# A change to a kernel

A Trainium2 kernel in raw Bass. Each change is traced through the code before it is run; then its result is given, and at the end why.

## The inputs

From the reference program:

~~~python
D_MODEL = 2048
BATCH = 1
SEQ = 512
DEPTH = 1
HEAD_DIM = 128
HEADS_PER_GROUP = 4
ATTN_GROUPS = ((128, 1), (512, 4), (2048, 16))
N_ATTN_HEADS = HEADS_PER_GROUP * len(ATTN_GROUPS)
ATTN_OUT_WIDTH = HEADS_PER_GROUP * HEAD_DIM
HQ = N_ATTN_HEADS * HEAD_DIM
SSM_WIDTH = D_MODEL // 2
SSM_GROUP = 16
SSM_GROUPS = SSM_WIDTH // SSM_GROUP
SSM_STATE = 64
D_FF = -(-8 * D_MODEL // (3 * 256)) * 256
IN_SIZES = (HQ, HQ, HQ, SSM_WIDTH, D_MODEL, D_MODEL)
IN_WIDTH = sum(IN_SIZES)
IN_SPLITS = tuple(int(i) for i in np.cumsum(IN_SIZES)[:-1])
EPS = 1e-6
DT_MIN = 1e-3
DT_MAX = 1e-1
kernel_name = 'hybrid_dilated_attn_s5_gated'
_drawn_inputs = setup_inputs
def setup_inputs(seed: int = 0) -> dict:
    key = jax.random.key(seed)
    ks = jax.random.split(key, 24)
    def nrm(k, shape, scale):
        return jax.random.normal(k, shape, jnp.float32) * scale
    def gain(k, n):
        return 1.0 + 0.02 * jax.random.normal(k, (DEPTH, n), jnp.float32)
    g, p, c = SSM_GROUPS, SSM_STATE, SSM_GROUP
    return {
        'x': nrm(ks[0], (BATCH, SEQ, D_MODEL), 1.0),
        'norm_mix_pre': gain(ks[1], D_MODEL),
        'w_in': nrm(ks[2], (DEPTH, D_MODEL, IN_WIDTH), D_MODEL ** -0.5),
        'w_attn_up': nrm(ks[3], (DEPTH, ATTN_OUT_WIDTH, D_MODEL), ATTN_OUT_WIDTH ** -0.5),
        'ssm_a_re': -0.5 + 0.01 * jax.random.normal(ks[4], (DEPTH, g, p), jnp.float32),
        'ssm_a_im': jnp.pi * jnp.arange(p, dtype=jnp.float32)[None, None, :] + 0.01 * jax.random.normal(ks[5], (DEPTH, g, p), jnp.float32),
        'ssm_log_dt': jax.random.uniform(ks[6], (DEPTH, g), jnp.float32, math.log(DT_MIN), math.log(DT_MAX)),
        'ssm_b_re': nrm(ks[7], (DEPTH, g, p, c), (2 * c) ** -0.5),
        'ssm_b_im': nrm(ks[8], (DEPTH, g, p, c), (2 * c) ** -0.5),
        'ssm_c_re': nrm(ks[9], (DEPTH, g, c, p), (2 * p) ** -0.5 * 4.0),
        'ssm_c_im': nrm(ks[10], (DEPTH, g, c, p), (2 * p) ** -0.5 * 4.0),
        'ssm_d': nrm(ks[11], (DEPTH, SSM_WIDTH), 1.0),
        'w_glu_v': nrm(ks[12], (DEPTH, SSM_WIDTH, D_MODEL), SSM_WIDTH ** -0.5),
        'w_glu_g': nrm(ks[13], (DEPTH, SSM_WIDTH, D_MODEL), SSM_WIDTH ** -0.5),
        'w_out': nrm(ks[14], (DEPTH, D_MODEL, D_MODEL), D_MODEL ** -0.5),
        'norm_mix_post': gain(ks[15], D_MODEL),
        'norm_ffn_pre': gain(ks[16], D_MODEL),
        'w_ffn_gate': nrm(ks[17], (DEPTH, D_MODEL, D_FF), D_MODEL ** -0.5),
        'w_ffn_up': nrm(ks[18], (DEPTH, D_MODEL, D_FF), D_MODEL ** -0.5),
        'w_ffn_down': nrm(ks[19], (DEPTH, D_FF, D_MODEL), D_FF ** -0.5),
        'norm_ffn_post': gain(ks[20], D_MODEL),
    }
def setup_inputs(seed=0):
    import zlib
    import numpy as np
    out = dict(_drawn_inputs(seed))
    spreads = {}
    factors = {'ssm_a_re': 8.0, 'norm_mix_post': 3.352, 'norm_ffn_pre': 3.499, 'norm_ffn_post': 4.975}
    for name, (base, spread) in spreads.items():
        noise = np.random.default_rng([zlib.crc32(name.encode()), seed]).standard_normal(out[name].shape)
        drawn = base * np.exp(spread * noise) if base else spread * noise
        out[name] = __import__('jax').numpy.asarray(drawn.astype(out[name].dtype))
    for name, factor in factors.items():
        out[name] = (out[name] * factor).astype(out[name].dtype)
    return out
~~~

## The kernel

This version passes the check below. Parts that the changes do not touch are left out, as marked.

~~~python
from contextlib import ExitStack
import math
import concourse.bass as bass
from concourse import mybir
F32 = mybir.dt.float32
F32R = mybir.dt.float32r
ALU = mybir.AluOpType
ACT = mybir.ActivationFunctionType
AX = mybir.AxisListType.X
P = 128
SEQ = 512
D = 2048
CLS = SEQ // P
KT = D // P
EPS = 1e-6
HEADS = 4
GROUPS = 3
HQ = HEADS * GROUPS * P
# ... lines 19 to 22 left out
CH = 16
HG = SSM // CH // 2
NST = 64
L = 8
NCH = SEQ // L
OCT = 8
OG = HG // OCT
KPAD = (2 * L - 1) * CH
# ... lines 31 to 40 left out
N_QKV = GROUPS * 12
B_U = 0
B_QKV = (16, 16 + N_QKV)
B_G0 = B_QKV[1] + N_QKV
B_AU = B_G0 + 8
B_Y0 = B_AU + 8
B_WO = B_Y0 + 4 * 8
B_FF = B_WO + 32
B_DN = B_FF + 16
MIX_UNITS = 2 * 7
# ... lines 51 to 56 stand in the diff
F0 = 4
GELU_AT = ((), (), (0, 1), (2, 3), (4, 5), (6, 7), (), ())
MRG_RUNS = ((0, 2), (2, 4), (4, 8), (8, 12), (12, 14), (14, 16))
def group(b, gh, e):
    return 16 * (b // 2) + 8 * gh + OG * (b % 2) + e
def slope(head):
    return 2.0 ** (-8.0 * (head + 1) / (HEADS * GROUPS))
def build(nc, A, out):
    ctx = ExitStack()
    with ctx:
        def sem(name):
            return ctx.enter_context(nc.semaphore(name))
# ... lines 69 to 72 left out
        a_hi, a_lo = (a_both[:, i, :, :] for i in range(2))
        raw = at_kb("raw", 64, [P, 4, 1024])
        w_hi = at_kb("w_hi", 80, [P, 2, 1024], F32R)
        w_lo = at_kb("w_lo", 88, [P, 2, 1024], F32R)
# ... lines 77 to 89 left out
        q_t = at_kb("q_t", 99, [P, GROUPS, 2, SEQ])
        k_t = at_kb("k_t", 111, [P, GROUPS, 2, SEQ])
        v_t = at_kb("v_t", 123, [P, GROUPS, CLS, 2 * P])
# ... lines 93 to 135 left out
        raw_b = at_kb("raw_b", 100, [P, 4, 1024])
# ... lines 137 to 161 left out
        mix_raw_b = at_kb("mix_raw_b", 191.75, [P, 4, 1024])
        mix_hi_b = at_kb("mix_hi_b", 161, [P, 2, 1024], F32R)
        mix_lo_b = at_kb("mix_lo_b", 169, [P, 2, 1024], F32R)
# ... lines 165 to 174 left out
        k1, k2 = slice(0, KT // 2), slice(KT // 2, KT)
        class Units:
            def __init__(self, first, g0, slot0, used, used_b, raws, hi, lo, t_sum, p1, u2, q, sums_hi, sums_lo,
                         sums_both):
                self.first, self.g0, self.slot0, self.used, self.used_b = first, g0, slot0, used, used_b
                self.raws, self.hi, self.lo, self.t_sum, self.p1, self.u2, self.q = raws, hi, lo, t_sum, p1, u2, q
                self.x_hi, self.x_lo = ([x[:, k1, quad[0]], *sums, x[:, k1, quad[1]], x[:, k2, quad[0]],
                                         x[:, k2, quad[1]]] for x, sums in ((a_hi, sums_hi), (a_lo, sums_lo)))
                self.x_both = {1: [sums_both[0][:, k] for k in range(KT // 2)],
                               3: [sums_both[2][:, k] for k in range(KT // 2)],
                               6: [a_both[:, :, KT // 2 + k, quad[1]] for k in range(KT // 2)]}
                self.x_both[2] = [sums_both[1][:, k] for k in range(KT // 2)]
                self.x_both[4] = [a_both[:, :, k, quad[1]] for k in range(KT // 2)]
                if g0:
                    self.x_both[0] = [a_both[:, :, k, quad[0]] for k in range(KT // 2)]
                    self.x_both[5] = [a_both[:, :, KT // 2 + k, quad[0]] for k in range(KT // 2)]
            def at(self, g, j):
                return 4 * g + (self.first + j - 4 * self.g0)
            def times7(self, g, j):
                return 28 * g + 7 * (self.first + j - 4 * self.g0)
            def slot(self, j, p):
                return (7 * j + p + self.slot0) % 4
            def blocks(self, j):
                r = self.raws[j % 2][:, :, :].rearrange("p s (k f n) -> p (s k) f n", f=2, n=P)
# ... lines 199 to 208 stand in the diff
        ps = ctx.enter_context(nc.psum_tensor("ps", [P, 8, 512], F32))
        def pair(p):
            return ps[:, 2 * p:2 * p + 2, :].rearrange("p b n -> p (b n)")
        u_d = nc.dram_tensor("u_d", [L, SSM, NCH], F32, kind="Internal").ap()
        g_d = nc.dram_tensor("g_d", [OCT, P, OG * 2 * P], F32, kind="Internal").ap()
        h_d = nc.dram_tensor("h_d", [OCT, P, OG * 2, (L + 1) * CH], F32, kind="Internal").ap()
# ... lines 215 to 219 left out
        k_d = nc.dram_tensor("k_d", [SSM, KPAD], F32, kind="Internal").ap()
        landed = [sem(f"landed{s}") for s in range(4)]
        hi_ready = sem("hi_ready")
        lo_ready = sem("lo_ready")
        piece_done = sem("piece_done")
# ... lines 225 to 257 left out
        k_copied = sem("k_copied")
        k_stored = sem("k_stored")
        g_made = sem("g_made")
        g_copied = sem("g_copied")
# ... lines 262 to 264 left out
        v_copied = sem("v_copied")
# ... lines 266 to 279 left out
        s_copied = sem("s_copied")
# ... lines 281 to 349 left out
        def load(sp, m, quads, w, row_tiles, rows0, cols0, n):
            if not isinstance(rows0, int):
                rows0 = sp.snap(rows0)
            if not isinstance(cols0, int):
                cols0 = sp.snap(cols0)
            src = w_tiles(w, row_tiles, rows0, cols0, n)
            if m >= 4:
# ... lines 357 to 364 stand in the diff
                act.wait_ge(piece_done, m - 3)
            elif m >= 2:
                act.wait_ge(piece_done, m - 1 + 4 * quads)
            if m == B_WO:
                act.wait_ge(product, PROD0 + 7 * MIX_UNITS - 1)
            if m == B_WO + 1:
                act.wait_ge(product, PROD0 + 7 * MIX_UNITS)
            nc.scalar.activation(w_hi[:, m % 2, :], raw[:, m % 4, :], ACT.Copy).then_inc(hi_ready, 1)
        def split_lo(dve, m, quads):
            dve.wait_ge(hi_ready, m + 1 + 4 * quads)
            nc.vector.tensor_tensor(w_lo[:, m % 2, :], raw[:, m % 4, :], w_hi[:, m % 2, :].bitcast(F32),
                                    ALU.subtract).then_inc(lo_ready, 1)
        def piece_f(pe, m, quads, banks, x_hi, x_lo, kt0, first, last, halfway=None, halves=False):
            pe.wait_ge(lo_ready, m + 1 + 4 * quads)
            wh = w_hi[:, m % 2, :].rearrange("p (k n) -> p k n", n=256)
            wl = w_lo[:, m % 2, :].rearrange("p (k n) -> p k n", n=256)
            for k in range(4):
                for f in range(2):
                    cols = slice(f * P, f * P + P)
                    o = ps[:, 2 * banks + f, :]
                    nc.tensor.matmul(o, wh[:, k, cols], x_hi[:, kt0 + k, :], start=first and k == 0, stop=False,
                                     skip_group_check=halves)
                    nc.tensor.matmul(o, wh[:, k, cols], x_lo[:, kt0 + k, :], start=False, stop=False,
                                     skip_group_check=halves)
                    mm = nc.tensor.matmul(o, wl[:, k, cols], x_hi[:, kt0 + k, :], start=False,
                                          stop=last and k == 3, skip_group_check=halves)
                if halfway and k == 1:
                    halfway()
            mm.then_inc(piece_done, 1)
        def piece_f_half(pe, m, h, wh, wl, kt0, first, halfway=None):
            pe.wait_ge(lo_ready, m + 1)
            wh = wh.rearrange("p (k n) -> p k n", n=256)
            wl = wl.rearrange("p (k n) -> p k n", n=256)
            toks = slice(2 * P * h, 2 * P * h + 2 * P)
            for k in range(4):
                for f in range(2):
# ... lines 401 to 404 left out
                    nc.tensor.matmul(o, wh[:, k, cols], a_lo[:, kt0 + k, toks], start=False, stop=False,
                                     skip_group_check=True)
                    mm = nc.tensor.matmul(o, wl[:, k, cols], a_hi[:, kt0 + k, toks], start=False, stop=False,
                                          skip_group_check=True)
                if halfway and k == 1:
                    halfway()
# ... lines 411 to 417 stand in the diff
        def first_split_hi(act, m):
            act.wait_ge(landed[m], 16)
            nc.scalar.activation(kept(m)[0], raw[:, m, :], ACT.Copy).then_inc(hi_ready, 1)
        def kept_split_lo(dve, m):
            dve.wait_ge(hi_ready, m + 1)
            nc.vector.tensor_tensor(kept(m)[1], raw[:, m % 4, :], kept(m)[0].bitcast(F32), ALU.subtract
                                    ).then_inc(lo_ready, 1)
# ... lines 425 to 433 left out
        def last_mix_pieces(pe):
            for c in range(CLS):
                toks = slice(c * P, c * P + P)
                o = ps[:, c, :]
                for i in range(4):
                    m = B_WO + 28 + i
                    if c == 0:
                        pe.wait_ge(lo_ready, m + 1)
                    wh, wl = (w.rearrange("p (k n) -> p k n", n=512) for w in kept(m))
# ... lines 443 to 447 left out
                    if c == CLS - 1:
                        mm.then_inc(piece_done, 1)
                if c < CLS - 1:
                    mm.then_inc(mixed, 1)
        def piece_v(pe, m, quads, banks, kt0, first, last):
            pe.wait_ge(lo_ready, m + 1 + 4 * quads)
            wh = w_hi[:, m % 2, :].rearrange("p (k n) -> p k n", n=256)
            wl = w_lo[:, m % 2, :].rearrange("p (k n) -> p k n", n=256)
            for k in range(4):
                for c in range(CLS):
                    o = ps[:, 2 * banks + c // 2, 256 * (c % 2):256 * (c % 2) + 256]
                    toks = slice(c * P, c * P + P)
                    nc.tensor.matmul(o, a_hi[:, kt0 + k, toks], wh[:, k, :], start=first and k == 0 and c % 2 == 0,
                                     stop=False, skip_group_check=True)
                    nc.tensor.matmul(o, a_hi[:, kt0 + k, toks], wl[:, k, :], start=False, stop=False,
                                     skip_group_check=True)
# ... lines 464 to 469 stand in the diff
            wl = w_lo[:, m % 2, :].rearrange("p (k n) -> p k n", n=512)
            for c in range(CLS):
                if before:
                    before(c)
                toks = slice(c * P, c * P + P)
                o = ps[:, bank0 + c, :]
# ... lines 476 to 482 left out
            mm.then_inc(piece_done, 1)
        def load_f(sp, n, groups, kt):
            if n < DKT and n % 2 == 0:
                sp.wait_ge(f_stored[n // 2 % 2], START + 16 * (n // 4) + 16)
            sp.wait_ge(f_lo_ready, F0 + n - 3 + 4 * groups)
# ... lines 488 to 494 stand in the diff
                act.wait_ge(piece_done, m - 3 + 4 * groups)
            if n == 0:
                act.wait_ge(unit_lo, LO0 + 7 * UNITS - 2)
            if n == 1:
                act.wait_ge(f_stored[0], START + 16 * FFG)
            nc.scalar.activation(FFN.hi[(n + 2) % 4], raw[:, n % 4, :], ACT.Copy).then_inc(hi_ready, 1)
            if n >= 2:
                act.wait_ge(piece_done, m - 1 + 4 * groups)
            f_split_hi(act, n, groups, f_hi[n % 2][:, :])
        def down_lo(dve, n, groups):
            dve.wait_ge(hi_ready, B_DN + n + 1 + 4 * groups)
            nc.vector.tensor_tensor(FFN.lo[(n + 2) % 4], raw[:, n % 4, :], FFN.hi[(n + 2) % 4].bitcast(F32),
                                    ALU.subtract).then_inc(lo_ready, 1)
            f_split_lo(dve, n, groups, f_lo[n % 2][:, :], f_hi[n % 2][:, :])
        def load_unit(sp, ph, g, j, w, cols):
            if not isinstance(cols, int):
                cols = sp.snap(cols)
            for i in range(4):
                if i == 0:
                    if ph is FFN and j == 1:
                        sp.wait_ge(sum_lo, 4)
                    if ph is MIX and j == 1:
                        sp.wait_ge(piece_done, B_WO)
                    sp.wait_ge(unit_lo, LO0 - 7 + ph.times7(g, j))
                if j == 0:
                    sp.wait_ge(lo_ready, (B_WO if ph is MIX else B_FF + 16) - 3 + i)
                sp.dma_start(ph.raws[j % 2][:, i, :].rearrange("p (k n) -> p k n", n=256),
                             w_tiles(w, 4, 4 * P * i, cols, 256)).then_inc((landed, landed_b)[j % 2][i], 16)
        def unit_landed(eng, ph, g, j, kh):
            for i in (2 * kh, 2 * kh + 1):
                if j % 2:
                    eng.wait_ge(landed_b[i], 32 * g + 16 * (ph.used_b + 1 + j // 2 - 2 * ph.g0))
                else:
                    eng.wait_ge(landed[i], 32 * g + 16 * (ph.used + 1 + j // 2 - 2 * ph.g0))
# ... lines 529 to 531 left out
        def operand_hi(act, ph, g, j, i):
# ... lines 533 to 537 left out
            nc.scalar.activation(by_kt(ph.hi[ph.slot(j, i)]), operand(ph, j, i), ACT.Copy).then_inc(unit_hi, 1)
# ... lines 539 to 556 left out
        def unit_product(pe, ph, g, j, p):
# ... lines 558 to 585 left out
            wh, wl = by_kt(ph.hi[slot]), by_kt(ph.lo[slot])
            wide = (unit_bank_all if p in (1, 2, 3) else unit_bank_halves)(j, "XZYWYXW"[p])
            for k in range(KT // 2):
# ... lines 589 to 596 left out
                mm = nc.tensor.matmul(o, wl[:, k, :], ph.x_hi[p][:, k, :], start=False, stop=k == KT // 2 - 1,
                                      skip_group_check=True)
            mm.then_inc(product, 1)
        def f_split_hi(act, n, groups, dst):
            act.wait_ge(f_in[n % 4], 16 * (n // 4 + 1) + 16 * groups)
            nc.scalar.activation(dst, f_raw[:, n % 4, :], ACT.Copy).then_inc(f_hi_ready, 1)
        def f_split_lo(dve, n, groups, dst, hi):
# ... lines 604 to 610 stand in the diff
            nc.vector.tensor_tensor(e_lo[:, i, :], raw[:, m % 4, :], e_hi[:, i, :].bitcast(F32), ALU.subtract
                                    ).then_inc(lo_ready, 1)
        def piece_d(pe, n, groups, first, last, bank_free=None):
            m = B_DN + n
            pe.wait_ge(lo_ready, m + 1 + 4 * groups)
            pe.wait_ge(f_lo_ready, F0 + n + 1 + 4 * groups)
            wh = FFN.hi[(n + 2) % 4].rearrange("p (d n) -> p d n", n=512)
            wl = FFN.lo[(n + 2) % 4].rearrange("p (d n) -> p d n", n=512)
            for c in (2, 3, 0, 1) if n == 0 else range(CLS):
                toks = slice(c * P, c * P + P)
# ... lines 621 to 629 left out
            mm.then_inc(piece_done, 1)
        def end_pieces(pe, n):
            for c in range(CLS):
                toks = slice(c * P, c * P + P)
                for d in range(2):
                    o = ps[:, 2 * c + d, :]
                    for i in range(4):
                        if c == 0 and d == 0:
                            pe.wait_ge(lo_ready, B_DN + n + i + 1)
                            pe.wait_ge(f_lo_ready, F0 + n + i + 1)
                        wh = e_hi[:, i, :].rearrange("p (d n) -> p d n", n=512)[:, d, :]
                        wl = e_lo[:, i, :].rearrange("p (d n) -> p d n", n=512)[:, d, :]
# ... lines 642 to 647 left out
        w_in, w_up = A["w_in"][0], A["w_attn_up"][0]
# ... lines 649 to 654 left out
        def _(sp):
            for what in ("x0", "x1", "w0", "w1", "x2", "w2", "x3", "w3"):
# ... lines 657 to 659 left out
                else:
                    load(sp, B_U + n, 0, w_in, 4, 4 * P * n, U_COL, 256)
# ... lines 662 to 664 left out
            for ri, name in enumerate(("ssm_c_re", "ssm_c_im")):
                sp.dma_start(c_raw[:, ri, :, :, :].rearrange("p k a n -> p (k a) n"),
                              A[name][0].rearrange("(k e) c p -> (e c) k p", e=8)).then_inc(c_in, 16)
# ... lines 668 to 677 stand in the diff
                load(sp, B_AU + k, 0, w_up, 4, 0, 256 * k, 256)
            for it in range(8):
                for k in range(4):
                    load(sp, B_Y0 + 4 * it + k, 0, (w_gv, w_gg)[k // 2], 4, 4 * P * (k % 2), 256 * it, 256)
            with sp.Fori(0, 3) as g:
                for j in range(4):
                    load_unit(sp, MIX, g, j, w_in, 512 * g + (GA_COL, GS_COL)[j % 2] + 256 * (j // 2 + 1))
            for j in range(2):
                load_unit(sp, MIX, 3, j, w_in, (GA_COL, GS_COL)[j] + 256 * 7)
            sp.wait_ge(unit_lo, LO0 + 7 * (MIX_UNITS - 1))
# ... lines 688 to 747 left out
        def pe_params(pe):
# ... lines 749 to 751 left out
            nc.tensor.matmul(ps[:, 7, P:2 * P], hot[:, :], hot[:, :], start=True, stop=True).then_inc(par_tr, 1)
# ... lines 753 to 758 left out
        def pe_lags(pe, b):
# ... lines 760 to 762 left out
            else:
                pe.wait_ge(g_copied, b)
# ... lines 765 to 774 left out
        def pe_inputs_turned(pe, b):
            pe.wait_ge(k_copied, b + 1)
            for e in range(OG):
                for ri in range(2):
                    mm = nc.tensor.transpose(
                        pair(3)[:, (2 * e + ri) * P:(2 * e + ri) * P + P],
                        bl[:, b % 4, e, ri, :, :].rearrange("p s i -> p (s i)"), ident[:, :])
            mm.then_inc(g_made, 1)
# ... lines 783 to 803 stand in the diff
                pe.wait_ge(q_copied, START + 3 * pr + 3)
                pe.wait_ge(k_act, START + 3 * pr + 3)
            if n >= 2:
                pe.wait_ge(biased, n - 1)
            qs = slice(c * P, c * P + P)
            s2 = pair(t % 2)
            nc.tensor.matmul(s2[:, 0:512], q_t[:, 0, h, qs], k_t[:, 0, h, :], start=True, stop=True)
# ... lines 811 to 813 left out
        def pe_first_scores(pe, pr, k):
            if k in (9, 10):
                pe_scores(pe, pr, k - 9)
        def pe_attention(pe, pr, next_piece=None):
            n0 = 8 * pr
            for t in range(2, 8 + 3):
                if t < 8:
                    pe_scores(pe, pr, t)
# ... lines 822 to 828 stand in the diff
                    for k in range(6):
                        mm = nc.tensor.transpose(pair(2)[:, k * P:k * P + P], sc[:, (t - 2) % 3, k * P:k * P + P],
                                                 ident[:, :])
                    mm.then_inc(probs_t, 1)
                if t >= 3:
                    h, c, n = (t - 3) // CLS, (t - 3) % CLS, n0 + t - 3
                    pe.wait_ge(probs_copied, n + 1)
                    if n >= 2:
                        pe.wait_ge(heads_lo, n - 1)
                    es = slice(h * P, h * P + P)
                    for k in range(6):
                        v = v_t[:, 0, k, es] if k < CLS else v_t[:, k - 3, c, es]
                        mm = nc.tensor.matmul(ps[:, 6 + (t - 3) % 2, 0:P], v, p_t[:, (t - 3) % 2, k * P:k * P + P],
                                              start=k == 0, stop=k == 5)
                    mm.then_inc(heads, 1)
                if t == 8 and next_piece:
                    pe.wait_ge(biased, n0 + 8)
                    next_piece()
        def pe_chunk_inputs(pe, b):
            pe.wait_ge(g_in[b % 2], 16 * (b // 2 + 1))
            if b == 0:
                pe.wait_ge(u_in, 16 * L)
                pe.wait_ge(heads_lo, 8)
            if b >= 2:
                pe.wait_ge(s_copied, b - 1)
            for e in range(OG):
                for ri in range(2):
                    for gh in range(2):
                        col = (2 * e + ri) * NCH
                        mm = nc.tensor.matmul(
                            ps[NST * gh:NST * gh + NST, 6 + b % 2, col:col + NCH],
                            g_r[:, b % 2, e, ri, NST * gh:NST * gh + NST], u_all[:, group(b, gh, e), :],
                            start=True, stop=True)
            mm.then_inc(s_made, 1)
# ... lines 863 to 895 left out
        def _(pe):
            pe.wait_ge(const, 1)
            pe.wait_ge(gain_in, 32)
            nc.tensor.transpose(ps[:, 7, 0:2 * KT], gain_rows[:, :], ident[0:2 * KT, 0:2 * KT]).then_inc(gain_tr, 1)
# ... lines 900 to 915 left out
            for it in range(2):
                for k in range(0 if it else 4, 8):
                    if k % 4 == 0:
                        pe.wait_ge(u_copied, START - 1 + 2 * it + k // 4)
                    piece_f(pe, B_U + k, 2 * it, k // 4, a_hi, a_lo, 4 * (k % 4), k % 4 == 0, k % 4 == 3,
                            halves=it == 0 and k < 4)
            def second_bank_pair(k):
                if k == 3:
# ... lines 924 to 939 stand in the diff
                piece_f(pe, B_G0 + k, 0, k // 4, a_hi, a_lo, 4 * (k % 4), k % 4 == 0, k % 4 == 3)
                if k >= 2:
                    pe_outputs(pe, k - 2)
# ... lines 943 to 970 left out
            pe.wait_ge(zw_made, START + MIX_UNITS - 1)
            pe.wait_ge(c21_made, START + MIX_UNITS - 1)
            for k in range(28):
                if k in (0, 1, 2, 4, 6, 7):
                    pe.wait_ge(mrg_lo, (0, 1, 2, 4, 6, 7).index(k) + 1)
                if k == 8:
                    pe.wait_ge(m_made, 7)
                    pe.wait_ge(c11_read, START + MIX_UNITS)
                    pe.wait_ge(zw_made, START + MIX_UNITS)
                    pe.wait_ge(c21_made, START + MIX_UNITS)
# ... lines 981 to 1046 left out
        def act_mix_square(act, n, d, c):
            if d == 3:
                if c < CLS - 1:
                    act.wait_ge(mixed, c + 1)
                else:
                    act.wait_ge(piece_done, B_FF)
# ... lines 1053 to 1063 left out
        def act_tables(act, half, k):
            if k in (3, 5, 7, 9):
                b = 4 * half + (k - 3) // 2
                act.wait_ge(g_made, b + 1)
                if b >= 1:
                    act.wait_ge(g_stored, 16 * b)
                nc.scalar.activation(g_st[:, :, :, :].rearrange("p a b n -> p (a b n)"), pair(3),
                                     ACT.Copy).then_inc(g_copied, 1)
                act.wait_ge(g_copied, b + 1)
                act.dma_start(g_d[b], g_st[:, :, :, :].rearrange("p a b n -> p (a b n)")).then_inc(g_stored, 16)
            if k == 10:
                act.wait_ge(k_copied, 4 * half + 4)
                for e in range(OG):
                    dst = bass.AP(tensor=k_d.tensor, offset=(group(4 * half, 0, e) * CH) * KPAD + (L - 1) * CH,
# ... lines 1078 to 1093 stand in the diff
            nc.scalar.activation(sc[:, t % 3, :], sc[:, t % 3, :], ACT.Exp, bias=smx[:, t % 3, 2:3],
                                 scale=SCALE, accum_out=smx[:, t % 3, 3:4]).then_inc(exped, 1)
        def act_first_exps(act, pr, k):
            if k == 12:
                act_exp(act, pr, 0)
                act_exp(act, pr, 1)
        def act_attention(act, pr, next_m=None):
            n0 = 8 * pr
            for t in range(2, 8 + 4):
                if 2 <= t < 10:
# ... lines 1104 to 1107 left out
                    nc.scalar.activation(p_t[:, t % 2, :], pair(2)[:, 0:768], ACT.Copy).then_inc(probs_copied, 1)
# ... lines 1109 to 1118 left out
        def _(act):
# ... lines 1120 to 1159 left out
            for it in range(2):
                for k in range(1, 9):
# ... lines 1162 to 1165 left out
                    if k % 4 == 0:
                        s = k // 4 - 1
                        act.wait_ge(piece_done, k + 8 * it)
# ... lines 1169 to 1178 left out
                                          u_st[:, s, f, :].rearrange("p (s n) -> p s n", s=L)
                                          ).then_inc(u_stored[s], 16)
            def u_is_stored(k):
# ... lines 1182 to 1194 stand in the diff
                if k % 4 == 0:
                    act.wait_ge(piece_done, B_G0 + k)
                    nc.scalar.activation((sig_a, sig_s)[k // 4 - 1][:, :], pair(k // 4 - 1), ACT.Sigmoid
                                         ).then_inc(gated, 1)
            def act_gelu(t):
# ... lines 1200 to 1206 left out
                nc.scalar.activation(y_hi[:, t, :], y_act[:, t % 2, :], ACT.Copy).then_inc(gelu_hi, 1)
            split_hi(act, B_AU + 1, 0)
            for k in range(1, 9):
                act.wait_ge(piece_done, B_AU + k)
                if k == 6:
                    act.wait_ge(y_turned, 4)
                nc.scalar.activation(mrg[:, 2 * k - 2:2 * k, :].rearrange("p a n -> p (a n)"), pair((k - 1) % 2),
                                     ACT.Copy).then_inc(au_copied, 1)
# ... lines 1215 to 1217 left out
            def gate_glu(it):
# ... lines 1219 to 1222 left out
                act.wait_ge(piece_done, B_Y0 + 4 * it + 4)
                nc.scalar.activation(sig_g[:, :], pair(2 * ((it + 1) % 2) + 1), ACT.Sigmoid).then_inc(gated, 1)
            def gate_sum_hi(c, i):
# ... lines 1226 to 1235 left out
                nc.scalar.activation(o, t[:, :, :], ACT.Copy).then_inc(gs_hi_ready, 1)
            def mrg_split_hi(i):
                a, b = MRG_RUNS[i]
                if i in (0, 3):
                    act.wait_ge(mrg_in[i // 3], 16)
                    act.wait_ge(product, PROD0 + 7 * MIX_UNITS - (2, 0)[i // 3])
                if i == 5:
                    act.wait_ge(m_made, 7)
                nc.scalar.activation(a_hi[:, a:b, :], mrg[:, a:b, :], ACT.Copy).then_inc(mrg_hi, 1)
# ... lines 1245 to 1253 left out
            act.wait_ge(piece_done, B_WO - 1)
            operand_hi(act, MIX, 0, 0, 0)
            act.wait_ge(piece_done, B_WO)
# ... lines 1257 to 1390 left out
            def act_product(g, j, p, last):
# ... lines 1392 to 1422 left out
                if p == 6:
# ... lines 1424 to 1431 left out
                    nc.scalar.activation(o, unit_bank_halves(j, "X")[:, 1, :], ACT.Copy).then_inc(c11_low, 1)
# ... lines 1433 to 1455 left out
            for c in range(CLS):
                for d in range(2):
                    if c < CLS - 1 or d == 0:
                        act.wait_ge(down, 2 * c + d + 1)
                    else:
                        act.wait_ge(piece_done, B_DN + DKT)
# ... lines 1462 to 1480 left out
        def _(dve):
# ... lines 1482 to 1504 left out
            def dve_tables(half, k):
                if k in (2, 4, 6, 8):
                    b = 4 * half + k // 2 - 1
                    dve.wait_ge(k_made, b + 1)
                    if b == 4:
                        dve.wait_ge(k_stored, 16 * OG)
                    st = k_st[:, b % 4 // 2, :, b % 2, :]
# ... lines 1512 to 1525 stand in the diff
                if n == 0:
                    dve.wait_ge(h_stored, 16 * OCT)
                    dve.wait_ge(g_stored, 16 * OCT)
# ... lines 1529 to 1548 left out
            def dve_first_scores(pr, k):
                if k == 11:
                    dve_scores(pr, 0)
                if k == 12:
                    dve_scores(pr, 1)
                    dve_norm(pr, 0)
# ... lines 1555 to 1637 left out
            def skips():
# ... lines 1639 to 1644 left out
                nc.vector.memset(ps[:, 6:8, 0:P], 0.0).then_inc(k_bank, 1)
            for it in range(2):
                for k in range(1, 9):
                    if it or k > 3:
                        split_lo(dve, B_U + k, 2 * it)
                    if it == 0 and k == 5:
                        steps_and_angles()
                    if it == 0 and k == 6:
# ... lines 1653 to 1661 stand in the diff
                if b == 0:
# ... lines 1663 to 1671 stand in the diff
                for gh in range(2):
                    ph = slice(NST * gh, NST * gh + NST)
                    half = slice(NST * (b % 2), NST * (b % 2) + NST)
                    ins = nc.vector.tensor_copy(
                        y_tok[b // 2][ph, :, half].rearrange("p l (e o) -> p e l o", o=CH),
                        ps[ph, y_bank(b, gh), :].rearrange("p (e l o) -> p e l o", e=OG, l=L))
# ... lines 1678 to 1990 left out
            def dve_product(g, j, p, last):
                u = FFN.at(g, j)
                first = isinstance(g, int) and g == 1 and j == 0
# ... lines 1994 to 2124 left out
        def _(pool):
# ... lines 2126 to 2178 left out
            def tables(half):
                for q in range(4):
# ... lines 2181 to 2187 left out
                    for dst, pw, src, n, signs in ((bl, lam_r, b_bar, L, (ALU.subtract, ALU.add)),
# ... lines 2189 to 2195 left out
                        for ri, (x, y) in enumerate(((xr, xi), (xi, xr))):
                            tt(t0, lr, x, ALU.mult)
                            link(tt(t1, li, y, ALU.mult))
                            last = tt(dst[:, q, :, ri, :, :], t0, t1, signs[ri])
# ... lines 2200 to 2251 left out
            with pool.Fori(0, NCH - 2) as n:
                prev = s_t[:, :, :, bass.ds(n + 1, 1)].rearrange("p g r n -> p g (r n)")
                tt(scan_t[:, 0, :, :], prev, scan_a[:, 0, :, :], ALU.mult)
                for r in range(2):
                    other = s_t[:, :, 1 - r, bass.ds(n + 1, 1)].rearrange("p g n -> p (g n)")
                    last = tt(scan_t[:, 1, :, r], other, scan_a[:, 1, :, r], ALU.mult)
# ... lines 2258 to 2264 left out
            def lag_tables(q):
                for s in range(L):
                    src = bass.AP(tensor=k_d.tensor, offset=16 * q * CH * KPAD + (L - 1 - s) * CH,
# ... lines 2268 to 2333 left out
~~~

## The check

Each version is built for the chip and then run in the instruction-level simulator with its race detector on. The run must end, and the outputs must be finite and agree with the reference within bounds. A version can fail by a data race, a semaphore race, a deadlock, NaN or inf, wrong values, a read of memory that it has not written, or a refusal by the build. The simulator fills memory that was never written with NaN and refuses most reads of bytes that still belong to an earlier tile.

## Change 1, to the kernel above

~~~diff
--- before.py
+++ after.py
@@ -51,6 +51,7 @@
 UNITS = MIX_UNITS + 4 * (FFG - 1)
 DN_USED = MIX_UNITS // 2 + 2 * (FFG - 1)
 PROD0 = 4
+V_EXTRA = 4
 LO0 = 8
 DKT = FF // P
 START = 2
@@ -199,10 +200,10 @@
                 return {(kh, f): r[:, 8 * kh:8 * kh + 8, f, :] for kh in range(2) for f in range(2)}
         def two(t):
             return [t[:, i, :] for i in range(2)]
-        MIX = Units(0, 0, 0, B_WO // 4, 0, (raw, mix_raw_b), two(w_hi) + two(mix_hi_b), two(w_lo) + two(mix_lo_b),
+        MIX = Units(0, 0, 0, B_WO // 4 + V_EXTRA, 0, (raw, mix_raw_b), two(w_hi) + two(mix_hi_b), two(w_lo) + two(mix_lo_b),
                     mix_t_sum, mix_p1, mix_u2, mix_q, [t[:, :, :] for t in gs_hi], [t[:, :, :] for t in gs_lo],
                     [t[:, :, :, :].rearrange("p k a n -> p k (a n)") for t in gs_both])
-        FFN = Units(MIX_UNITS, 1, 2, (B_FF + 16) // 4 + MIX_UNITS // 2, MIX_UNITS // 2, (raw, raw_b),
+        FFN = Units(MIX_UNITS, 1, 2, (B_FF + 16) // 4 + V_EXTRA + MIX_UNITS // 2, MIX_UNITS // 2, (raw, raw_b),
                     two(w_hi) + two(w_hi_b), two(w_lo) + two(w_lo_b), t_sum, p1_s, u2_s, q_s,
                     [s_hi[:, i] for i in (2, 0, 1)], [s_lo[:, i] for i in (2, 0, 1)],
                     [s_both[:, i].rearrange("p k a n -> p k (a n)") for i in (2, 0, 1)])
@@ -357,8 +358,17 @@
                 sp.wait_ge(lo_ready, m - 3 + 4 * quads)
             sp.dma_start(raw[:, m % 4, :].rearrange("p (k n) -> p k n", n=src.shape[-1]), src
                          ).then_inc(landed[m % 4], 16)
+        def load_wide_v(sp, m, rows0, cols0):
+            sp.wait_ge(lo_ready, m - 3)
+            for g in range(2):
+                src = w_in[rows0:rows0 + 2 * P, cols0 + 512 * g:cols0 + 512 * g + 2 * P]
+                sp.dma_start(raw[:, m % 4, :].rearrange("p (k g n) -> p k g n", k=2, g=2)[:, :, g, :],
+                             src.rearrange("(k p) n -> p k n", p=P)).then_inc(landed[m % 4], 16)
+        def loads(m):
+            extra = sum(min(max((m - first) // 4 - 3, 0), 2) for first in B_QKV)
+            return m // 4 + 1 + extra
         def split_hi(act, m, quads):
-            act.wait_ge(landed[m % 4], 16 * (m // 4 + 1 + (MIX_UNITS // 2 if m >= B_WO else 0)) + 16 * quads)
+            act.wait_ge(landed[m % 4], 16 * (loads(m) + (MIX_UNITS // 2 if m >= B_WO else 0)) + 16 * quads)
             if m in (B_FF + 2, B_FF + 3):
                 act.wait_ge(piece_done, B_FF)
             elif m in (B_WO + 30, B_WO + 31) or (m in (B_U + 4, B_U + 5) and quads == 0):
@@ -411,7 +421,7 @@
             if h:
                 mm.then_inc(piece_done, 1)
         def kept_split_hi(act, m):
-            act.wait_ge(landed[m % 4], 16 * (m // 4 + 1 + MIX_UNITS // 2))
+            act.wait_ge(landed[m % 4], 16 * (loads(m) + MIX_UNITS // 2))
             if m < B_FF:
                 act.wait_ge(mrg_lo, len(MRG_RUNS))
             nc.scalar.activation(kept(m)[0], raw[:, m % 4, :], ACT.Copy).then_inc(hi_ready, 1)
@@ -464,6 +474,18 @@
                     mm = nc.tensor.matmul(o, a_lo[:, kt0 + k, toks], wh[:, k, :], start=False,
                                           stop=last and k == 3, skip_group_check=True)
             mm.then_inc(piece_done, 1)
+        def piece_v_wide(pe, m, k2, first, last):
+            pe.wait_ge(lo_ready, m + 1)
+            wh = w_hi[:, m % 2, :].rearrange("p (k n) -> p k n", n=512)
+            wl = w_lo[:, m % 2, :].rearrange("p (k n) -> p k n", n=512)
+            for k in range(2):
+                for c in range(CLS):
+                    o = ps[:, 4 + c, :]
+                    toks = slice(c * P, c * P + P)
+                    nc.tensor.matmul(o, a_hi[:, k2 + k, toks], wh[:, k, :], start=first and k == 0, stop=False)
+                    nc.tensor.matmul(o, a_hi[:, k2 + k, toks], wl[:, k, :], start=False, stop=False)
+                    mm = nc.tensor.matmul(o, a_lo[:, k2 + k, toks], wh[:, k, :], start=False, stop=last and k == 1)
+            mm.then_inc(piece_done, 1)
         def piece_t(pe, m, quads, bank0, x_hi, x_lo, kt0, first, last, before=None, done=None):
             pe.wait_ge(lo_ready, m + 1 + 4 * quads)
             wh = w_hi[:, m % 2, :].rearrange("p (k n) -> p k n", n=512)
@@ -488,7 +510,7 @@
             sp.dma_start(f_raw[:, n % 4, :], f_d[bass.ds(kt, 1)].rearrange("k p n -> p (k n)")).then_inc(f_in[n % 4], 16)
         def down_hi(act, n, groups):
             m = B_DN + n
-            act.wait_ge(landed[n % 4], 16 * (m // 4 + DN_USED + 1) + 16 * groups)
+            act.wait_ge(landed[n % 4], 16 * (loads(m) + DN_USED) + 16 * groups)
             if n < 4:
                 act.wait_ge(product, PROD0 + 7 * UNITS - 3 + n)
             else:
@@ -604,7 +626,7 @@
             dve.wait_ge(f_hi_ready, n + 1 + 4 * groups)
             nc.vector.tensor_tensor(dst, f_raw[:, n % 4, :], hi.bitcast(F32), ALU.subtract).then_inc(f_lo_ready, 1)
         def end_split_hi(act, i, m):
-            act.wait_ge(landed[m % 4], 16 * (m // 4 + DN_USED + 1))
+            act.wait_ge(landed[m % 4], 16 * (loads(m) + DN_USED))
             nc.scalar.activation(e_hi[:, i, :], raw[:, m % 4, :], ACT.Copy).then_inc(hi_ready, 1)
         def end_split_lo(dve, i, m):
             dve.wait_ge(hi_ready, m + 1)
@@ -668,10 +690,15 @@
             for k in range(4, 16):
                 load(sp, B_U + k, 0, w_in, 4, 4 * P * (k % 4), U_COL + 256 * (k // 4), 256)
             for pr in range(2):
-                with sp.Fori(0, GROUPS) as g:
-                    for k in range(12):
-                        col = HQ * (k // 4) + 256 * pr
-                        load(sp, B_QKV[pr] + k, 3 * g, w_in, 4, 4 * P * (k % 4), 512 * g + col, 256)
+                for g in range(2):
+                    for k in range(8):
+                        load(sp, B_QKV[pr] + 8 * g + k, 0, w_in, 4, 4 * P * (k % 4),
+                             512 * g + HQ * (k // 4) + 256 * pr, 256)
+                for k in range(8):
+                    load_wide_v(sp, B_QKV[pr] + 16 + k, 2 * P * k, 2 * HQ + 256 * pr)
+                for k in range(12):
+                    load(sp, B_QKV[pr] + 24 + k, 0, w_in, 4, 4 * P * (k % 4),
+                         512 * 2 + HQ * (k // 4) + 256 * pr, 256)
             for k in range(8):
                 load(sp, B_G0 + k, 0, w_in, 4, 4 * P * (k % 4), (GA_COL, GS_COL)[k // 4], 256)
             for k in range(8):
@@ -783,21 +810,31 @@
         def pe_tables(pe, half, k):
             if 1 <= k <= 8:
                 (pe_lags, pe_inputs_turned)[(k - 1) % 2](pe, 4 * half + (k - 1) // 2)
-        def pe_qkv(pe, pr, g, between=None, ks=range(12)):
+        def pe_qk(pe, pr, g, ks=range(8), between=None):
             for k in ks:
-                m, quads, kt0, first, last = B_QKV[pr] + k, 3 * g, 4 * (k % 4), k % 4 == 0, k % 4 == 3
+                i = (0, 8, 24)[g] + k
                 if k == 0:
                     pe.wait_ge(q_copied, START + 3 * pr + g)
                 if k == 4:
                     pe.wait_ge(k_act, START + 3 * pr + g)
-                if k == 8:
-                    pe.wait_ge(v_copied, START + 3 * pr + g)
-                if k < 8:
-                    piece_f(pe, m, quads, k // 4, a_hi, a_lo, kt0, first, last)
-                else:
-                    piece_v(pe, m, quads, 2, kt0, first, last)
+                piece_f(pe, B_QKV[pr] + i, 0, k // 4, a_hi, a_lo, 4 * (k % 4), k % 4 == 0, k % 4 == 3)
                 if between:
-                    between(k)
+                    between(i)
+        def pe_v_wide(pe, pr):
+            pe.wait_ge(v_copied, START + 2 * pr)
+            if pr == 0:
+                pe.wait_ge(k_copied, 4)
+                pe.wait_ge(g_copied, 4)
+            else:
+                pe.wait_ge(s_copied, OCT)
+            for k in range(8):
+                piece_v_wide(pe, B_QKV[pr] + 16 + k, 2 * k, k == 0, k == 7)
+        def pe_v(pe, pr, between=None):
+            pe.wait_ge(v_copied, START + 2 * pr + 1)
+            for k in range(4):
+                piece_v(pe, B_QKV[pr] + 32 + k, 0, 2, 4 * k, k == 0, k == 3)
+                if between:
+                    between(8 + k)
         def pe_scores(pe, pr, t):
             h, c, n = t // CLS, t % CLS, 8 * pr + t
             if t == 0:
@@ -822,7 +859,7 @@
                 if 2 <= t < 10:
                     n = n0 + t - 2
                     if t == 2:
-                        pe.wait_ge(v_copied, START + 3 * pr + 3)
+                        pe.wait_ge(v_copied, START + 2 * pr + 2)
                     pe.wait_ge(normed, n + 1)
                     if n >= 1:
                         pe.wait_ge(probs_copied, n)
@@ -924,16 +961,21 @@
                     pe.wait_ge(u_copied, START + 4)
             pe.wait_ge(par_banks, 1)
             pe.wait_ge(u_copied, START + 3)
-            pe_qkv(pe, 0, 0, lambda k: (pe_tables(pe, 0, k), second_bank_pair(k)))
-            pe_qkv(pe, 0, 1)
-            pe_qkv(pe, 0, 2, lambda k: (pe_tables(pe, 1, k), pe_first_scores(pe, 0, k)))
+            for g in range(2):
+                pe_qk(pe, 0, g, between=lambda i: (pe_tables(pe, 0, i), second_bank_pair(i)))
+            pe_v_wide(pe, 0)
+            pe.wait_ge(v_copied, START + 1)
+            pe_qk(pe, 0, 2, between=lambda i: pe_tables(pe, 1, i - 24))
+            pe_v(pe, 0, lambda k: (pe_tables(pe, 1, k), pe_first_scores(pe, 0, k)))
             pe.wait_ge(k_copied, 8)
             pe.wait_ge(g_copied, 8)
-            pe_attention(pe, 0, lambda: pe_qkv(pe, 1, 0, ks=(0,)))
-            pe_qkv(pe, 1, 0, lambda k: pe_chunk_inputs(pe, k - 2) if 2 <= k < 2 + OCT else None, range(1, 12))
-            pe_qkv(pe, 1, 1)
-            pe_qkv(pe, 1, 2, lambda k: pe_first_scores(pe, 1, k))
-            pe.wait_ge(s_copied, OCT)
+            pe_attention(pe, 0, lambda: pe_qk(pe, 1, 0, (0,)))
+            for g in range(2):
+                pe_qk(pe, 1, g, range(0 if g else 1, 8),
+                      lambda i: pe_chunk_inputs(pe, i - 2) if 2 <= i < 2 + OCT else None)
+            pe_v_wide(pe, 1)
+            pe_qk(pe, 1, 2)
+            pe_v(pe, 1, lambda k: pe_first_scores(pe, 1, k))
             pe_attention(pe, 1)
             pe.wait_ge(biased, 16)
             for k in range(8):
@@ -1078,16 +1120,22 @@
                                   ap=[[KPAD, CH], [OG * CH * KPAD, 8], [1, P]])
                     act.dma_start(dst, k_st[32 * e:32 * e + CH, :, :, :, :].rearrange("p q a b n -> p (q a b) n")
                                   ).then_inc(k_stored, 16)
-        def act_qkv(act, pr, g, after=None, ks=range(1, 13)):
-            for k in ks:
-                split_hi(act, B_QKV[pr] + k, 3 * g)
-                if k == 5:
-                    nc.scalar.activation(q_t[:, bass.ds(g, 1), :, :].rearrange("p g h n -> p (g h n)"), pair(0),
+        def act_qkv(act, pr, first=1, after=None):
+            for i in range(first, 37):
+                split_hi(act, B_QKV[pr] + i, 0)
+                if i in (5, 13, 29):
+                    g = (5, 13, 29).index(i)
+                    nc.scalar.activation(q_t[:, g, :, :].rearrange("p h n -> p (h n)"), pair(0),
                                          ACT.Copy).then_inc(q_copied, 1)
+                if i == 25:
+                    act.wait_ge(piece_done, B_QKV[pr] + 24)
+                    for g in range(2):
+                        copied = nc.scalar.activation(v_t[:, g, :, :], ps[:, 4:8, 256 * g:256 * g + 256], ACT.Copy)
+                    copied.then_inc(v_copied, 1)
                 if after:
-                    after(k)
-            act.wait_ge(piece_done, B_QKV[pr] + 12 + 12 * g)
-            nc.scalar.activation(v_t[:, bass.ds(g, 1), :, :].rearrange("p g c n -> p (g c n)"), pair(2),
+                    after(i)
+            act.wait_ge(piece_done, B_QKV[pr] + 36)
+            nc.scalar.activation(v_t[:, 2, :, :].rearrange("p c n -> p (c n)"), pair(2),
                                  ACT.Copy).then_inc(v_copied, 1)
         def act_exp(act, pr, t):
             act.wait_ge(negmax, 8 * pr + t + 1)
@@ -1182,13 +1230,10 @@
                 if k == 4:
                     act.wait_ge(u_stored[0], START + 64)
                     act.wait_ge(u_stored[1], START + 64)
-            act_qkv(act, 0, 0, lambda k: (u_is_stored(k), act_tables(act, 0, k)))
-            act_qkv(act, 0, 1)
-            act_qkv(act, 0, 2, lambda k: (act_tables(act, 1, k), act_first_exps(act, 0, k)))
+            act_qkv(act, 0, after=lambda i: (u_is_stored(i), act_tables(act, 0, i), act_tables(act, 1, i - 24),
+                                             act_first_exps(act, 0, i - 24)))
             act_attention(act, 0, B_QKV[1])
-            act_qkv(act, 1, 0, ks=range(2, 13))
-            act_qkv(act, 1, 1)
-            act_qkv(act, 1, 2, lambda k: act_first_exps(act, 1, k))
+            act_qkv(act, 1, 2, lambda i: act_first_exps(act, 1, i - 24))
             act_attention(act, 1)
             for k in range(1, 9):
                 split_hi(act, B_G0 + k, 0)
@@ -1512,14 +1557,15 @@
                     link(nc.vector.tensor_copy(st, ps[:, 6:8, 0:P]))
                     i = 4 * (b // 2) + b % 2
                     tt(st[:, :, 0:CH], st[:, :, 0:CH], d_blk[:, i:i + 3:2, :], ALU.add).then_inc(k_copied, 1)
-            def dve_qkv(pr, g, between=None, ks=range(1, 13)):
-                for k in ks:
-                    split_lo(dve, B_QKV[pr] + k, 3 * g)
-                    if k == 9:
-                        nc.vector.tensor_copy(k_t[:, bass.ds(g, 1), :, :].rearrange("p g h n -> p (g h n)"),
+            def dve_qkv(pr, first=1, between=None):
+                for i in range(first, 37):
+                    split_lo(dve, B_QKV[pr] + i, 0)
+                    if i in (9, 17, 33):
+                        g = (9, 17, 33).index(i)
+                        nc.vector.tensor_copy(k_t[:, g, :, :].rearrange("p h n -> p (h n)"),
                                               pair(1)).then_inc(k_act, 1)
                     if between:
-                        between(k)
+                        between(i)
             def dve_scores(pr, t):
                 h, c, n = t // CLS, t % CLS, 8 * pr + t
                 s = t % 3
@@ -1653,9 +1699,7 @@
                         powers()
                     if it == 0 and k == 7:
                         skips()
-            dve_qkv(0, 0, lambda k: dve_tables(0, k))
-            dve_qkv(0, 1)
-            dve_qkv(0, 2, lambda k: (dve_tables(1, k), dve_first_scores(0, k)))
+            dve_qkv(0, between=lambda i: (dve_tables(0, i), dve_tables(1, i - 24), dve_first_scores(0, i - 24)))
             dve_attention(0, B_QKV[1])
             def dve_chunk_inputs(b):
                 dve.wait_ge(s_made, b + 1)
@@ -1663,9 +1707,8 @@
                     nc.vector.memset(s_t[:, :, :, 0:1], 0.0).then_inc(s_zero, 1)
                 nc.vector.tensor_copy(s_t[:, OG * b:OG * b + OG, :, 1:NCH + 1].rearrange("p e r n -> p (e r) n"),
                                       ps[:, 6 + b % 2, :].rearrange("p (a n) -> p a n", n=NCH)).then_inc(s_copied, 1)
-            dve_qkv(1, 0, lambda k: dve_chunk_inputs(k - 3) if 3 <= k < 3 + OCT else None, range(2, 13))
-            dve_qkv(1, 1)
-            dve_qkv(1, 2, lambda k: dve_first_scores(1, k))
+            dve_qkv(1, 2, lambda i: (dve_chunk_inputs(i - 3) if 3 <= i < 3 + OCT else None,
+                                     dve_first_scores(1, i - 24)))
             dve_attention(1)
             def dve_outputs(b):
                 dve.wait_ge(y_made, b + 1)
~~~

### Trace

1. Hunks in order.
- `V_EXTRA = 4` is added to `used` of MIX and FFN (waits on `landed`).
- `load_wide_v`: two DMAs into one `raw` slot, both on `landed[m % 4]`; `loads(m)` replaces `m // 4 + 1` in `split_hi`, `kept_split_hi`, `down_hi`, `end_split_hi`.
- `piece_v_wide`: V of groups 0 and 1 accumulates in banks 4..7.
- SP order per pr: q0,k0 (i 0..7), q1,k1 (8..15), wide V (16..23), q2,k2 (24..31), v2 (32..35).
- `pe_qk`, `pe_v_wide`, `pe_v` replace `pe_qkv`; `v_copied` rises twice per pr; `s_copied, OCT` moves into `pe_v_wide`.
- `act_qkv`, `dve_qkv` become one loop, i = 1..36; ACT copies `ps[:, 4:8]` at i = 25.

2. Do the `landed` counts match? B_QKV = (16, 52), both multiples of 4. For pr 0 the wide pieces are m = 32..39. `extra` is (m-16)//4-3 clamped to 0..2: m = 31 gives 0, m = 32 gives 1, m = 36 gives 2. Slot 0: m = 0,4,...,28 is 8 loads, m = 32 adds two, total 10; `loads(32)` = 8+1+1 = 10. m = 36: 12 = 9+1+2. For pr 1, m = 68: 17+1+2+1 = 21, counted as 18 pieces plus extras at 32, 36, 68. From m = 72 on, extra = 4 = V_EXTRA, matching the Units changes. Exact.

3. Two DMAs in flight on one semaphore: the Trainium skill, "DMA: Bandwidth & Descriptors", warns that a partial count proves nothing. `split_hi` waits for the sum of both (160 at m = 32), and the next load to the slot waits `lo_ready, m - 3`, which follows that wait. The two destinations `[:, :, g, :]` are disjoint. No intermediate value is waited on.

4. Layout. `raw` as (k=2, g=2, n=256); `wh[:, k, :]` is 512 columns, (g n). Rows 256k..256k+255 are k-tiles 2k, 2k+1, equal to `k2 + k`. Columns 2·HQ + 256·pr + 512·g are the old V columns. Bank 4+c holds tokens c, columns (g, head pair); `ps[:, 4:8, 256g:256g+256]` is [P, 4, 256], the shape of `v_t[:, g, :, :]`. Each bank gets one `start` at the first matmul and a `stop` at the last; 512 fp32 fills one bank.

5. Counts on `q_copied`, `k_act`: three per pr, as before. q0 copy at i = 5 follows `split_hi(m+5)`, which waits `piece_done, m-1`, covering pieces i 0..3. i = 13 covers 8..11, i = 29 covers 24..27. k copies at i = 9, 17, 33 follow `hi_ready` of that piece, whose split waited for pieces up to i-2 = 7, 15, 31. PE overwrites pair(0) at i = 8 only after `q_copied, START+1`. No cycle: ACT i = 5 needs only piece 3; `k_act` for PE i = 12 comes at DVE i = 9.

6. `v_copied`. pr 0: wide waits START, copy at i = 25 gives START+1, last copy START+2; pr 1 waits START+2, START+3, attention START+4. Only the second copy at i = 25 increments; ACT is a strict FIFO, and the line `act.wait_ge(piece_done, B_QKV[pr] + 24)` precedes both. For pr 0, `pe.wait_ge(v_copied, START + 1)` stands before piece 24: ACT reaches i = 25 after piece 23 is done (`piece_done` ≥ 40), needing nothing of piece 24. Live.

7. Banks 6, 7 before wide V, pr 0. Tables half 0 use `ps[:, 6:8, 0:P]` and pair(3); `k_copied, 4` (DVE i = 8) and `g_copied, 4` (ACT i = 9) order both readers. Banks 4, 5: `par_banks, 1` is waited before the first `pe_qk`. After wide V, `pe_lags` b = 4 at i = 25 follows the `v_copied` wait, so the copy of banks 6, 7 precedes it.

8. Does `pe_lags` depend on bank contents? `skips()` zeroes `ps[:, 6:8, 0:P]` once. Between b = 0 and b = 1 `pe_inputs_turned` already overwrites all of pair(3), so later lags meet non-zero data in the old flow too. Now wide V leaves data and set written-bits before b = 4; before, fp32 transposes left both as well, by the Trainium skill, "PSUM — Partial Sum Buffer". The matmul flags of `pe_lags` (lines 765 to 774) are left out; the printed lines show no changed state.

9. Wide V, pr 1. Banks 6, 7: `s_copied, OCT` orders the DVE chunk copies (i = 3..10); `pe_chunk_inputs` runs at i = 2..9, now across g = 0, 1. Heads of pr 0 in banks 6, 7 are covered by `heads_lo, 8` at b = 0. Banks 4, 5 were last read by ACT's `p_t` copies; PE waited `probs_copied, n + 1` up to 8 in attention 0. Ordered.

10. After wide V, pr 1: q2, k2 use banks 0..3; `pe_v` writes pair(2) after `v_copied, START+3`; attention writes banks 6, 7 later on PE, behind the same wait.

11. Writes of `v_t`. pr 1, i = 25: the readers were attention 0's head matmuls on PE; ACT has waited `piece_done` of later PE pieces, and matmuls complete in program order. pr 0: `v_t[:, 0]` is now first written at i = 25 instead of after 12, later; `v_t[:, 1]` at 25 instead of 24; group 2 unchanged. Moved earlier are `q_t[:, 1]` (i = 13, was 17) and `k_t[:, 1]` (i = 17, was 21). Addresses 103..107 KB and 115..119 KB. Whether an earlier tile overlays them, for example table staging, sits in lines 77 to 135, left out. `u_is_stored` at i = 4, and the half-0 table work on ACT and DVE at i ≤ 10, all precede these writes in queue order; `k_stored` DMAs issued at i = 10 may still be in flight at i = 13 and 17, though neither old nor new code shows a wait for them before DVE i = 26, so an overlay with `k_st` is not indicated.

12. For pr 1 the earlier `q_t[:, 1]` and `k_t[:, 1]` writes follow `pe_scores` of pr 0 through the same `piece_done` chain.

13. Hooks. `act_tables(act, 0, i)` acts only at 3,5,7,9,10; half 1 at i = 27..34; `act_first_exps` at i = 36; `dve_first_scores` at 35, 36; PE `between(8 + k)` gives table step 8 at i = 32 and scores at 33, 34. These are the old positions of group 2 (24 + k). Scores at i = 33 wait `k_act, START+3`, given at DVE i = 33 after piece 31. `second_bank_pair` fires once, at i = 3. No duplicate firing.

14. The removed `sp.Fori` takes no wait with it; all arguments are now ints and `quads` = 0 gives the same absolute counts (m + 12g before). `w_in` in `load_wide_v` is bound before the SP block runs.

15. Weighing: no printed line shows a fault. The riskiest new access is the wide accumulation into banks 6, 7, closed by `k_copied, 4`, `g_copied, 4`, `s_copied, OCT` before it and the `v_copied` waits after it. The residual risk is an unseen overlay on the earlier q and k writes. The forecast is a pass.

Verdict before the run: it passes the check (chance of passing: 82 in 100).

### Result

The version passed the check. It also gave the right result on a Trainium2 chip.

## Why change 1 passed

A near version failed with a data race:

~~~text
RaceCondition: Single-core race (core 0)
READ(raw_50) without proper synchronization with prior op WRITE(raw_50) that updates landed0 to 1584, but this READ only waited on landed0 >= 1568. The prior op is SDMA packets on HWDGE queue of SP (qSPDynamicHW) engines 0,1,2,3,4,5,6,7,8,9,10,11,12,13,14,15 (#593 on engine 0).
Prior Instruction I-1059 :  SP DMACopy out=[dt.float32@raw_50_set:[[4096, 128], [1, 1024]], R64[SP_bcreg0_lo:SP_bcreg0_hi]] in=[dt.float32@in_w_ffn_down_set:R[SP_tmp_1057][[2048, 128], [1, 1024]], R64[SP_bcreg0_lo:SP_bcreg0_hi]] queue=qSPDynamicHW mode=Copy oob_is_err=True cce_op=AluOpType.bypass single_packet=False ant_dge_precooked=True  update:S[landed0]+=16
[cut]
~~~

From that version to this one:

~~~diff
--- before.py
+++ after.py
@@ -627,5 +627,5 @@
             nc.vector.tensor_tensor(dst, f_raw[:, n % 4, :], hi.bitcast(F32), ALU.subtract).then_inc(f_lo_ready, 1)
         def end_split_hi(act, i, m):
-            act.wait_ge(landed[m % 4], 16 * (m // 4 + DN_USED + 1))
+            act.wait_ge(landed[m % 4], 16 * (loads(m) + DN_USED))
             nc.scalar.activation(e_hi[:, i, :], raw[:, m % 4, :], ACT.Copy).then_inc(hi_ready, 1)
         def end_split_lo(dve, i, m):
~~~

The weak point is the count on `landed`. `load_wide_v` issues two DMAs per piece, each adding 16 to `landed[m % 4]`. Pieces m = 32..39 and m = 68..75 are wide, two per slot per pr, so from m = 72 on every slot carries 4 extra increments, 64 counts. Every later wait on `landed` must include them, through `loads(m)` or `V_EXTRA`.

The rule, from the code and from the Trainium skill, "DMA: Bandwidth & Descriptors": a reader of `raw` must stand behind a wait for the full count, including its own load (ACT's own wait on `landed`, or for DVE the wait on `hi_ready` of the ACT copy that follows it); a smaller value does not show that the data landed.

The near version kept `16 * (m // 4 + DN_USED + 1)` in `end_split_hi`, 64 too low. FFG is not printed; the `f_stored` waits in `load_f` and `down_hi` point to FFG = DKT / 4 = 11, so DN_USED = 7 + 2 × 10 = 27. The message's 1584 = 16 × 99 then fits m = 268 = B_DN + 84, where `loads(m)` = 67 + 1 + 4 = 72 and 72 + 27 = 99. The old line asked only for 16 × (67 + 27 + 1) = 1520; the 1568 in the message fits the wait that ACT had already passed for the slot's previous piece, 16 × (71 + 27). On this count the write that the message names, the `w_ffn_down` load raising `landed0` to 1584, is the piece's own load; the one line that differs is the wait before the copy into `e_hi`. With `loads(m)` the wait becomes 16 × (72 + 27) = 1584. The original line was right earlier because each piece had one load.

The trace in hindsight. The forecast was right. Step 2 decided it: it counted the loads and found "extra = 4 = V_EXTRA" from m = 72, which is what `end_split_hi` needs, though only step 1 named that function. Step 11 says "`v_t[:, 1]` at 25 instead of 24": the old copy for group 1 came after its k = 12, at position 24 in both hi-split and piece count, so that holds; the addresses 103..107 and 115..119 also hold. Steps 8 and 11 rested on left-out lines (`pe_lags` flags, overlays on `q_t`, `k_t`); the pass with the race detector and the correct chip result settle both for these inputs.

To carry over. When a change adds DMAs on a cumulative semaphore, find every later wait on that semaphore, down to the last phase of the kernel, and recount each against the new number of increments.
